# A change to a kernel

A Trainium2 kernel in Tile. Each change is traced through the code before it is run; then its result is given, and at the end why.

## The inputs

From the reference program:

~~~python
D_MODEL = 1024
BATCH = 1
SEQ = 512
DEPTH = 1
CHUNK = 64
EPS = 1e-6
A_HEADS = 8
A_DK = 128
A_DV = 256
CONV_W = 4
B_HEADS = 4
B_DK = 256
B_DV = 512
ROPE_BASE = 10000.0
D_FF = 4 * D_MODEL
A_QK = A_HEADS * A_DK
A_V = A_HEADS * A_DV
B_QK = B_HEADS * B_DK
B_V = B_HEADS * B_DV
IN_SIZES = (A_QK, A_QK, A_V, A_V, A_HEADS, A_HEADS, B_QK, B_QK, B_V, B_V, D_MODEL, D_MODEL)
D_IN = sum(IN_SIZES)
GRID_W = 64
HEAD_DIM = 64
NA_HEADS = 8
NA_KH_MAX = 8
NA_KW = 16
NA_QBLK = 16
NA_BAND = 2 * NA_KW
NA_W = NA_HEADS * HEAD_DIM
GQA_HEADS = 8
GQA_KV_HEADS = 2
GQA_QBLK = 128
ROPE_THETA = 10000.0
GQA_Q_W = GQA_HEADS * HEAD_DIM
GQA_KV_W = GQA_KV_HEADS * HEAD_DIM
MEM_TOKENS = 256
MEM_HEADS = 4
MEM_HEAD_DIM = 128
MEM_W = MEM_HEADS * MEM_HEAD_DIM
N_BRANCH = 3
BRANCH_WIDTH = 512
GATE_W = N_BRANCH * D_MODEL
IN_W = 3 * NA_W + GQA_Q_W + 2 * GQA_KV_W + MEM_W + GATE_W
N_EXPERTS = 16
EC_CAPACITY_FACTOR = 2
D_FF_EXPERT = 1024
LN_EPS = 1e-5
RMS_EPS = 1e-6
NEG_INF = -1e30
def setup_inputs(seed=0):
    out = dict(first_inputs(seed))
    for name, value in second_inputs(seed + 1).items():
        if name != "x":
            out[name + "_2"] = value
    return out
def setup_inputs(seed=0):
    import zlib
    import numpy as np
    out = dict(_drawn_inputs(seed))
    spreads = {}
    factors = {'b_gate_2': 8.0,
     'na_rpb_2': 8.0,
     'gqa_q_gain_2': 8.0,
     'gqa_k_gain_2': 8.0,
     'ln2_b_2': 2.75}
    for name, (base, spread) in spreads.items():
        noise = np.random.default_rng([zlib.crc32(name.encode()), seed]).standard_normal(out[name].shape)
        drawn = base * np.exp(spread * noise) if base else spread * noise
        out[name] = __import__('jax').numpy.asarray(drawn.astype(out[name].dtype))
    for name, factor in factors.items():
        out[name] = (out[name] * factor).astype(out[name].dtype)
    return out
~~~

## The kernel

This version passes the check below. Parts that the changes do not touch are left out, as marked.

~~~python
import math
from contextlib import ExitStack
from itertools import chain, islice as take
import numpy as np
import concourse.bass as bass
import concourse.tile as tile
from concourse import bacc, bass_utils, mybir
F32 = mybir.dt.float32
F32R = mybir.dt.float32r
I32 = mybir.dt.int32
U32 = mybir.dt.uint32
AF = mybir.ActivationFunctionType
OP = mybir.AluOpType
AX = mybir.AxisListType
PSUM = bass.MemoryType.PSUM
P = 128
D = 1024
T = 512
EPS = 1e-6
LN_EPS = 1e-5
ALPHA = 2.0 ** 0.25
NE = 16
CAP = 64
def units_t(w):
    k, n = w.shape
    return np.ascontiguousarray(
        w.reshape(k // 1024, 8, P, n // P, P).transpose(3, 0, 2, 1, 4)
    ).reshape(n // P, k // 1024, P, 1024)
def units_o(w, kb=2):
    k, n = w.shape
    c = 1024 // kb
    return np.ascontiguousarray(
        w.reshape(k // (kb * P), kb, P, n // c, c).transpose(3, 0, 2, 1, 4)
    ).reshape(n // c, k // (kb * P), P, 1024)
def cols(v):
    return np.ascontiguousarray(np.asarray(v).reshape(-1, P).T)
# ... lines 37 to 137 left out
class Builder:
    def __init__(self, tc, d, out, dump=None):
        self.tc, self.nc, self.d, self.out = tc, tc.nc, d, out
        self.dump = dump or (lambda name, ap: None)
    def load(self, pool, name, shape, src=None, eng=None, dtype=F32, tag=None, bufs=None):
        t = pool.tile(shape, dtype, name=name, tag=tag or name, bufs=bufs)
        src = self.d[name] if src is None else src
        dst = t if len(shape) == len(src.shape) else t.rearrange(
            {3: "p a b -> p (a b)", 4: "p a b c -> p (a b c)"}[len(shape)])
        (eng or self.nc.scalar).dma_start(dst, src)
        return t
    def unit(self, src, pool=None, bufs=None):
        nc = self.nc
        if pool is not None:
            raw = self.wp.tile([P, 1024], F32, name="raw", tag="raw", bufs=self.RAW)
            nc.sync.dma_start(raw, src)
            hi = pool.tile([P, 1024], F32R, name="rhi", tag="rhi", bufs=bufs)
            lo = pool.tile([P, 1024], F32R, name="rlo", tag="rlo", bufs=bufs)
# ... lines 156 to 158 left out
        raw = self.wp.tile([P, n], F32, name="raw", tag="raw", bufs=self.RAW)
        nc.sync.dma_start(raw, src)
        hi = self.wp.tile([P, n], F32R, name="whi", tag="whi", bufs=self.SPL)
        nc.scalar.copy(hi, raw)
        lo = self.wp.tile([P, n], F32R, name="wlo", tag="wlo", bufs=self.SPL)
# ... lines 164 to 166 left out
    def mm3(self, ps, a, b, start, stop):
        mm = self.nc.tensor.matmul
        mm(ps, a[0], b[0], start=start, stop=False)
        mm(ps, a[0], b[1], start=False, stop=False)
        mm(ps, a[1], b[0], start=False, stop=stop)
    @staticmethod
    def blk(x, k):
        return tuple(t[k] if isinstance(t, list) else t[:, k] for t in x)
    def proj_t(self, srcs, x, n=T):
        ps = self.pp.tile([P, T], F32, name="mm", tag="mm")[:, :n]
        for g, src in enumerate(srcs):
            hi, lo = self.unit(src)
            for k in range(8):
                s = slice(k * P, k * P + P)
                self.mm3(ps, (hi[:, s], lo[:, s]), self.blk(x, g * 8 + k), g == 0 and k == 0,
                         g == len(srcs) - 1 and k == 7)
        return ps
    @staticmethod
    def tok(x, k, tb):
        return tuple(t[tb][:, k] if isinstance(t, list) else t[:, k, tb * P:tb * P + P] for t in x)
    def proj_o(self, srcs, x, k0=0, kb=2, nt=4, last=True):
        n = 1024 // kb
        ps = [self.pp.tile([P, T], F32, name="mm", tag="mm")[:, :n] for _ in range(nt)]
        for g, src in enumerate(srcs):
            hi, lo = self.unit(src)
            for tb in range(nt):
                for k in range(kb):
                    s = slice(k * n, k * n + n)
                    kk = k0 + g * kb + k
                    self.mm3(ps[tb], self.tok(x, kk, tb), (hi[:, s], lo[:, s]),
                             g == 0 and k == 0, g == len(srcs) - 1 and k == kb - 1)
        return ps
    def rsqrt(self, src, n):
        nc = self.nc
        v = nc.vector
        i0 = self.sm.tile([P, n], I32, name="rsi", tag="rsi")
        y = self.sm.tile([P, n], F32, name="rsy", tag="rsy")
        a = self.sm.tile([P, n], F32, name="rsa", tag="rsa")
        v.tensor_scalar(i0, src.bitcast(I32), 1, None, op0=OP.logical_shift_right)
        v.tensor_scalar(y.bitcast(I32), i0, -1.0, float(0x5F3759DF), op0=OP.mult, op1=OP.add)
        if n == 1:
            half = self.sm.tile([P, 1], F32, name="rsh", tag="rsh")
# ... lines 209 to 217 left out
    def split(self, hi, lo, full):
        self.nc.scalar.copy(hi, full)
        self.nc.vector.tensor_tensor(lo, full, hi.bitcast(F32), OP.subtract)
    def rows_rstd(self, x, n, eps, mean):
        nc = self.nc
        ss = self.sm.tile([P, 4], F32, name="ss", tag="ss")
        for tb in range(4):
            j = self.wk.tile([P, 1024], F32, name="junk", tag="junk", bufs=1)
            nc.scalar.activation(j[:, :n], x[:, tb], AF.Square, accum_out=ss[:, tb:tb + 1])
        nc.vector.tensor_scalar(ss, ss, 1.0 / mean, eps, op0=OP.mult, op1=OP.add)
        return self.rsqrt(ss, 4)
    def layer1(self):
# ... lines 230 to 232 left out
        with tc.tile_pool(name="l1c", bufs=1, reuse_waits="tile") as cp:
            xn = cp.tile([P, 8, T], F32R, name="xnhi"), cp.tile([P, 8, T], F32R, name="xnlo")
            with tc.tile_pool(name="xin", bufs=1, side="right", reuse_waits="tile") as xp:
# ... lines 236 to 239 left out
                self.wbh = [cp.tile([P, 8, 16], F32R, name="wb" + c) for c in "hl"]
                for tb in (0, 2):
                    ss = self.sm.tile([P, 2], F32, name="ssx", tag="ssx")
                    for j in range(2):
                        t = self.wk.tile([P, 1024], F32, name="junk", tag="junk", bufs=1)
# ... lines 245 to 253 left out
            oa_d = self.dp.tile([P, 16, T], F32, name="oa_d")
            gate_d = self.dp.tile([P, 16, T], F32, name="gate_d")
            zb_d = self.dp.tile([P, 16, T], F32, name="zb_d")
            ob_d = self.dp.tile([P, 16, T], F32, name="ob_d")
            ya_d = self.dp.tile([P, 8, T], F32, name="ya_d")
            side = self.side_units(xn, gate_d, zb_d)
            self.rv = {h: cp.tile([P, 4, T], F32, name="rv", tag="rv", bufs=2) for h in range(2)}
            with tc.tile_pool(name="oan", bufs=1, reuse_waits="tile") as op:
# ... lines 262 to 264 left out
            bp = brb.enter_context(tc.tile_pool(name="brb", bufs=1, side="right", reuse_waits="tile"))
            near = self.near(bp, 4)
            self.retention(xn, ncols, ob_d, near, zb_d, side, cp)
            ob = self.spooled(brb.enter_context(
                tc.tile_pool(name="brb2", bufs=1, side="right", reuse_waits="tile")), ob_d, 12, near)
# ... lines 270 to 275 left out
        def late(name):
            return self.late.enter_context(
                tc.tile_pool(name=name, bufs=1, side="right", reuse_waits="tile"))
        with tc.tile_pool(name="l1m", bufs=1, reuse_waits="tile") as cp:
            mg = cp.tile([P, 8, T], F32R, name="mghi"), cp.tile([P, 8, T], F32R, name="mglo")
            def merge_in(i, ps):
                def get(src, tag):
                    t = self.wk.tile([P, T], F32, name=tag, tag=tag, bufs=2)
                    nc.gpsimd.dma_start(t, src)
                    return t
                ga, gb, ya = get(gate_d[:, i], "cy"), get(gate_d[:, 8 + i], "ct"), get(ya_d[:, i], "sd")
                v.scalar_tensor_tensor(ya, ga, 1.0, ya, op0=OP.add, op1=OP.mult)
                v.scalar_tensor_tensor(gb, gb, 1.0, ps, op0=OP.add, op1=OP.mult)
                v.tensor_tensor(ya, ya, gb, OP.add)
                act.activation(mg[0][:, i], ya, AF.Copy, scale=0.5)
                v.scalar_tensor_tensor(mg[1][:, i], ya, 0.5, mg[0][:, i].bitcast(F32),
                                       op0=OP.mult, op1=OP.subtract)
# ... lines 293 to 297 left out
            x1 = cp.tile([P, 4, D], F32, name="x1")
            self.x2_d = self.dp.tile([T, D], F32, name="x2_d")
            self.mk = lp.tile([P, 4, 256], F32, name="mk")
            self.mv = lp.tile([P, 2, T], F32, name="mv")
# ... lines 302 to 304 left out
            self.x2t = lp.tile([P, 8, T], F32R, name="x2hi"), lp.tile([P, 8, T], F32R, name="x2lo")
            self.mlp(x1, mg)
    def branch_a(self, xn, oa_d, near, ya_d, side):
        w = self.d["w_bra"]
        with self.tc.tile_pool(name="bra", bufs=1, reuse_waits="tile") as bp:
            oa = self.spooled(bp, oa_d, 14, near)
            for _ in side:
                pass
            for i in range(8):
                self.to_dram(ya_d[:, i], self.proj_t([w[i, 0], w[i, 1]], oa))
    def to_dram(self, dst, ps):
        t = self.wk.tile([P, T], F32, name="sd", tag="sd", bufs=2)
        self.nc.scalar.copy(t, ps)
        self.nc.gpsimd.dma_start(dst, t)
    def spooled(self, pool, src, n, near=((), ())):
        nc = self.nc
        out = [], []
        tiles = [[pool.tile([P, min(2, n - i), T], F32R, name="sp%s%d" % (c, i)) for c in "hl"]
                 for i in range(0, n, 2)]
        for i, (hi, lo) in enumerate(tiles):
            m = hi.shape[1]
            t = pool.tile([P, 2, T], F32, name="spraw", tag="spraw", bufs=3)[:, :m]
# ... lines 327 to 332 left out
    def near(self, pool, n):
        return [[pool.tile([P, T], F32R, name="near%s%d" % (c, i)) for i in range(n)] for c in "hl"]
    def put_block(self, dst, i, near, t):
        n = i - (dst.shape[1] - len(near[0]))
        if n < 0:
            self.nc.gpsimd.dma_start(dst[:, i], t)
        else:
            self.split(near[0][n], near[1][n], t)
    def mem_in(self, mem):
        for i in range(2):
            t = self.wp.tile([P, 4, 256], F32, name="raw", tag="raw", bufs=self.RAW)
            self.nc.sync.dma_start(t, self.d["memt"][:, i * 1024:i * 1024 + 1024].rearrange("p (a b) -> p a b", a=4))
            self.split(mem[0][:, 4 * i:4 * i + 4], mem[1][:, 4 * i:4 * i + 4], t)
    def row(self, pool, i, eng=None):
        t = pool.tile([P, D], F32, name="row%d" % i, tag="row%d" % i)
        (eng or self.nc.scalar).dma_start(t, self.d["n_rows"][i:i + 1, :].to_broadcast([P, D]))
        return t
    def sumsq(self, acc, parts):
        nc = self.nc
        s = self.sm.tile([P, len(parts)], F32, name="sq_p", tag="sq_p")
        for i, p in enumerate(parts):
            j = self.wk.tile([P, 1024], F32, name="junk", tag="junk", bufs=1)
            nc.scalar.activation(j[:, :p.shape[1]], p, AF.Square, accum_out=s[:, i:i + 1])
        if len(parts) == 2:
            nc.vector.tensor_tensor(acc, s[:, 0:1], s[:, 1:2], OP.add)
            return acc
        return s
    def rstd(self, parts, n, eps):
        nc = self.nc
        s = self.sm.tile([P, 1], F32, name="rst", tag="rst")
        s = self.sumsq(s, parts)
        nc.vector.tensor_scalar(s, s, 1.0 / n, eps, op0=OP.mult, op1=OP.add)
        return self.rsqrt(s, 1)
    def rows_to_cols(self, x, tb, dst):
        nc = self.nc
        ts = slice(tb * P, tb * P + P)
        for b in range(0, 8, 4):
            ps = self.pp.tile([P, T], F32, name="tp", tag="g").rearrange("p (b c) -> p b c", b=4)
            for j in range(4):
                nc.tensor.transpose(ps[:, j], x[:, (b + j) * P:(b + j) * P + P], self.ident)
            nc.scalar.copy(dst[0][:, b:b + 4, ts], ps)
            nc.vector.tensor_tensor(dst[1][:, b:b + 4, ts], ps, dst[0][:, b:b + 4, ts].bitcast(F32),
                                    OP.subtract)
    def resident(self, srcs, pool, bufs):
        return [self.unit(s, pool, bufs) for s in srcs]
    def out_tb(self, units, x, tb, n=512):
        ps = self.pp.tile([P, T], F32, name="mm", tag="mm")
        m = 2 * len(units)
        for kk in range(m):
            hi, lo = units[kk // 2]
            s = slice(kk % 2 * 512, kk % 2 * 512 + 512)
            self.mm3(ps, self.tok(x, kk, tb), (hi[:, s], lo[:, s]), kk == 0, kk == m - 1)
        return ps
    def mix1(self, mg, x1):
        nc, d = self.nc, self.d
        v = nc.vector
        with self.tc.tile_pool(name="mix", bufs=1, reuse_waits="tile") as mp:
            w = [self.resident([d["w_o"][c, g] for g in range(4)], mp, 8) for c in range(2)]
            post, pre = self.row(mp, 0), self.row(mp, 6)
            mem = mp.tile([P, 8, 256], F32R, name="memhi"), mp.tile([P, 8, 256], F32R, name="memlo")
# ... lines 393 to 395 left out
            for tb in range(4):
                ps = [self.out_tb(w[c], mg, tb) for c in range(2)]
                r = self.rstd(ps, float(D), EPS)
                for c in range(2):
                    s = slice(c * T, c * T + T)
                    t = self.wk.tile([P, T], F32, name="sd", tag="sd", bufs=2)
# ... lines 402 to 404 left out
                t = mp.tile([P, D], F32, name="hrow", tag="hrow", bufs=1)
# ... lines 406 to 411 left out
    def mlp(self, x1, hn):
        tc, nc, d = self.tc, self.nc, self.d
        v, act = nc.vector, nc.scalar
        with tc.tile_pool(name="mlp", bufs=1, reuse_waits="tile") as mp:
            ah, al = self.x2t
            acc = mp.tile([P, 4, D], F32, name="acc")
            post = self.row(mp, 1)
            for f in range(4):
                for i in range(8):
                    ps = self.proj_t([d["w_up"][f * 8 + i, 0]], hn)
                    t = self.wk.tile([P, T], F32, name="cy", tag="cy", bufs=2)
# ... lines 423 to 451 left out
    def retention(self, xn, ncols, ob_d, near, zb_d, side, cp):
        tc, nc, d = self.tc, self.nc, self.d
        with tc.tile_pool(name="ret", bufs=1, reuse_waits="tile") as rp:
            rope = self.load(rp, "rope", [P, 2, T])
            nbh = rp.tile([P, 16], F32, name="nbh")
# ... lines 457 to 460 left out
            for h in range(4):
                nxt = {}
                fill = [self.ret_proj(h + 1, xn, nxt, rp, rope)] if h < 3 else []
                if h in (1, 2):
                    self.rv[h + 1] = cp.tile([P, 4, T], F32, name="rv", tag="rv", bufs=2)
# ... lines 466 to 469 left out
    def ret_proj(self, h, xn, cur, rp, rope):
# ... lines 471 to 473 left out
        for n, base in (("q", 0), ("k", 8)):
            o = [[rp.tile([P, T], F32R, name="r%s%d%s" % (n, i, c)) for c in "hl"] for i in range(2)]
# ... lines 476 to 479 left out
            for i, (c1, c2, op) in enumerate(((cos, sin, OP.subtract), (sin, cos, OP.add))):
                t = [rp.tile([P, T], F32, name="rt", tag="rt", bufs=4) for _ in range(2)]
# ... lines 482 to 486 left out
    def ret_v(self, h, xn):
        ps = self.proj_o([self.d["w_vb"][h, g] for g in range(4)], xn)
        for tb in range(4):
            self.nc.scalar.copy(self.rv[h][:, tb], ps[tb])
        yield
    def ret_head(self, h, cur, ob_d, near, zb_d, rp, nbh):
# ... lines 493 to 496 left out
        for b in range(4):
            z = rp.tile([P, T], F32, name="rz", tag="rz", bufs=4)
            nc.gpsimd.dma_start(z, zb_d[:, 4 * h + b])
            zs.append(z)
        dec = rp.tile([P, T], F32, name="dec", tag="dec", bufs=2)
        nc.scalar.dma_start(dec, self.d["ret"][:, h * T:h * T + T])
        vs = [rp.tile([P, 4, T], F32R, name="rv" + c) for c in "hl"]
# ... lines 504 to 506 left out
        for i in range(4):
            n = T - i * P
            ps = pp.tile([P, T], F32, name="rs", tag="g")
# ... lines 510 to 512 left out
            t = rp.tile([P, T], F32, name="rt", tag="rt", bufs=4)
            v.tensor_tensor(t[:, :n], ps[:, :n], dec[:, :n], OP.mult)
            pt.append([rp.tile([P, T], F32R, name="pt%d%s" % (i, c)) for c in "hl"])
            self.split(pt[i][0][:, :n], pt[i][1][:, :n], t[:, :n])
        yield
        o = rp.tile([P, 4, T], F32, name="ro", tag="ro", bufs=1)
        for j in range(4):
            ps = pp.tile([P, T], F32, name="rp", tag="g")
# ... lines 521 to 529 left out
        for b in range(4):
            ps = pp.tile([P, T], F32, name="rt_p", tag="g")
            for j in range(4):
                pe.transpose(ps[:, j * P:j * P + P], o[:, j, b * P:b * P + P], self.ident)
            t = self.wk.tile([P, T], F32, name="sd", tag="sd", bufs=2)
# ... lines 535 to 537 left out
    def side_units(self, xn, gate_d, zb_d):
        nc, d = self.nc, self.d
        for i in range(32):
            ps = self.proj_t([(d["w_gb"] if i < 16 else d["w_gate"])[i % 16, 0]], xn)
            t = self.wk.tile([P, T], F32, name="sd", tag="sd", bufs=2)
            nc.scalar.activation(t, ps, AF.Tanh, scale=0.5)
            if i < 16:
                nc.vector.scalar_tensor_tensor(t, t, 1.0, ps, op0=OP.add, op1=OP.mult)
            nc.gpsimd.dma_start((zb_d if i < 16 else gate_d)[:, i % 16], t)
            yield
    def gdn(self, xn, ncols, oa_d, near, side):
        tc, nc, d, pp = self.tc, self.nc, self.d, self.pp
        v, act, pe = nc.vector, nc.scalar, nc.tensor
        NT = 4
        with tc.tile_pool(name="gdn", bufs=1, reuse_waits="tile") as gp:
            adt = gp.tile([P, 16], F32, name="adt")
# ... lines 554 to 560 left out
            nah = gp.tile([P, 2], F32, name="nah")
            v.tensor_scalar(nah, ncols[:, 0:2], 0.5, None, op0=OP.mult)
            ones = gp.tile([P, P], F32, name="ones")
            v.memset(ones, 1.0)
            zero = gp.tile([P, T], F32, name="sq", tag="sq")
            v.memset(zero, 0.0)
            l_d = [self.dp.tile([NT, P * P + P], F32, name="l_d%d" % i) for i in range(2)]
            t_d = [self.dp.tile([NT, P * P + P], F32, name="t_d%d" % i) for i in range(2)]
            for t in t_d:
                nc.gpsimd.dma_start(self.whole(t), zero.rearrange("p (t c) -> p t c", t=NT))
            g_d = self.dp.tile([8, T], F32, name="g_d")
            wbh = self.wbh
            bps = pp.tile([P, T], F32, name="bd", tag="mm")[:16]
            for k in range(8):
                self.mm3(bps, (wbh[0][:, k], wbh[1][:, k]), (xn[0][:, k], xn[1][:, k]), k == 0, k == 7)
            bds = gp.tile([16, T], F32, name="bds")
            act.copy(bds, bps)
            bd = pp.tile([P, T], F32, name="bdt", tag="g")
# ... lines 579 to 581 left out
            def sm(name):
                return gp.tile([P, 8, NT], F32, name=name)
# ... lines 584 to 587 left out
            ea = gp.tile([P, 8], F32, name="ea")
# ... lines 589 to 601 left out
            gps = pp.tile([P, T], F32, name="gps", tag="g")
            pe.matmul(gps[:, 0:32], cum, gf, start=True, stop=True)
            pe.matmul(gps[:, 32:64], ones, gf, start=True, stop=True)
            gt = pp.tile([P, T], F32, name="gt", tag="g")[:8]
            for tb in range(NT):
                pe.matmul(gt[:, tb * P:tb * P + P], g[:, :, tb], cum, start=True, stop=True)
            gts = gp.tile([8, T], F32, name="gts")
# ... lines 609 to 635 left out
    def merge(main, fill, every):
        n = 0
        for _ in main:
            n += 1
            if n % every == 0:
                next(fill, None)
        for _ in fill:
            pass
    def gdn_proj(self, h, xn, cur, gp, cw):
        d = self.d
        cur["kq"] = kq = gp.tile([P, 2, T], F32, name="kq", tag="kq", bufs=2)
        cur["v"] = vv = gp.tile([P, 2, T], F32, name="v", tag="v", bufs=2)
        cur["zs"] = []
        for u, dst in ((8 + h, kq[:, 0]), (h, kq[:, 1]), (16 + 2 * h, vv[:, 0]), (17 + 2 * h, vv[:, 1])):
            self.conv_silu(self.proj_t([d["w_qkvz"][u, 0]], xn), cw[:, u], dst)
            yield
    def gdn_z(self, h, xn, cur, gp):
        nc, d = self.nc, self.d
        for e in range(2):
            zp = self.proj_t([d["w_qkvz"][32 + 2 * h + e, 0]], xn)
            zt = self.wk.tile([P, T], F32, name="ct", tag="ct", bufs=2)
            nc.scalar.activation(zt, zp, AF.Tanh, scale=0.5)
            zs = gp.tile([P, T], F32, name="zs", tag="zs", bufs=2)
            nc.vector.scalar_tensor_tensor(zs, zt, 1.0, zp, op0=OP.add, op1=OP.mult)
            cur["zs"].append(zs)
            yield
    def conv_silu(self, ps, cwb, out, bufs=2):
        v, act = self.nc.vector, self.nc.scalar
        y = self.wk.tile([P, T], F32, name="cy", tag="cy", bufs=bufs)
        t = self.wk.tile([P, T], F32, name="ct", tag="ct", bufs=bufs)
        act.activation(y, ps, AF.Copy, scale=cwb[:, 3:4])
        for s in (1, 2, 3):
            v.scalar_tensor_tensor(y[:, s:], ps[:, :T - s], cwb[:, 3 - s:4 - s], y[:, s:],
                                   op0=OP.mult, op1=OP.add)
        act.activation(t, y, AF.Tanh)
        v.scalar_tensor_tensor(out, t, 1.0, y, op0=OP.add, op1=OP.mult)
    @staticmethod
    def whole(t):
        return bass.AP(tensor=t.tensor, offset=t.offset, ap=[[P, P], [P * P + P, 4], [1, P]])
    def gdn_head(self, h, cur, oa_d, near, gp, cw, nah, dmask, lev, eye, ones, beta, gc, egc, egl, ld,
# ... lines 676 to 678 left out
        NT = 4
        dk = 128
        ident = self.ident
        def tl(name, shape, bufs=1):
            return gp.tile(shape, F32, name=name, tag=name, bufs=bufs)
        def ps4(name):
            return pp.tile([P, T], F32, name=name, tag="g").rearrange("p (t c) -> p t c", t=NT)
        def bc(col, n):
            return col.unsqueeze(2).to_broadcast([P, NT, n])
        kq, vv = cur["kq"], cur["v"]
        k, q = kq[:, 0], kq[:, 1]
        gb = tl("gb", [P, NT, P], 2)
# ... lines 691 to 694 left out
        ss = self.sm.tile([P, 8], F32, name="ss8", tag="ss8")
        for tb in range(NT):
            j = self.wk.tile([P, 1024], F32, name="junk", tag="junk", bufs=1)
# ... lines 698 to 700 left out
        st = pp.tile([P, T], F32, name="st", tag="g")
# ... lines 702 to 723 left out
        for tb in range(NT):
            if tb % 2 == 0:
                kk = pp.tile([P, T], F32, name="kk", tag="g").rearrange("p (t a c) -> p t a c", t=2, a=2)
# ... lines 727 to 733 left out
        def diag(t):
            return bass.AP(tensor=t.tensor, offset=t.offset, ap=[[16 * P + 16, 32], [P, 16], [1, 16]])
# ... lines 736 to 792 left out
        for tb in range(NT):
            if tb % 2 == 0:
                ups = pp.tile([P, T], F32, name="ups", tag="g")
# ... lines 796 to 808 left out
        S = None
        for tb in range(NT):
            po = pp.tile([P, T], F32, name="po", tag="g")
# ... lines 812 to 817 left out
            if tb < 3:
                ps2 = pp.tile([P, T], F32, name="ps2", tag="g")[:, :256]
# ... lines 820 to 829 left out
            S = S2
            yield
        ss = self.sm.tile([P, 4], F32, name="ss", tag="ss")
        for tb in range(NT):
            j = self.wk.tile([P, 1024], F32, name="junk", tag="junk", bufs=1)
# ... lines 835 to 843 left out
        for e in range(2):
# ... lines 845 to 847 left out
            oa = self.wk.tile([P, T], F32, name="sd", tag="sd", bufs=2)
# ... lines 849 to 852 left out
    def layer2(self):
        tc, nc, d = self.tc, self.nc, self.d
        v = nc.vector
        with tc.tile_pool(name="l2", bufs=1, reuse_waits="tile") as cp:
            y_d = self.dp.tile([P, 12, T], F32, name="y_d")
            gate_d = self.dp.tile([P, 24, T], F32, name="gate2_d")
# ... lines 859 to 864 left out
            with tc.tile_pool(name="yt", bufs=1, reuse_waits="tile") as bp:
# ... lines 866 to 870 left out
                self.acc = self.right("acc").tile([P, 4, D], F32, name="acc")
                self.x3_d = self.dp.tile([T, D], F32, name="x3_d")
                for tb in range(4):
                    nc.gpsimd.dma_start(self.acc[:, tb], self.x2_d[tb * P:tb * P + P])
                mp = self.late.enter_context(
                    tc.tile_pool(name="mg2", bufs=1, side="right", reuse_waits="tile"))
                mg = tuple(zip(*[[mp.tile([P, 8, P], F32R, name="mg%s%d" % (c, tb)) for c in "hl"]
# ... lines 878 to 883 left out
    def right(self, name):
        return self.keep.enter_context(self.tc.tile_pool(name=name, bufs=1, side="right", reuse_waits="tile"))
    def attention(self, yt, gates):
# ... lines 887 to 889 left out
        with tc.tile_pool(name="att", bufs=1, reuse_waits="tile") as ap:
            self.ap = ap
            cur = {}
            with tc.tile_pool(name="na", bufs=1, reuse_waits="tile") as self.np:
# ... lines 894 to 897 left out
            with tc.tile_pool(name="gqa", bufs=1, reuse_waits="tile") as self.np:
# ... lines 899 to 901 left out
    def na_proj(self, x, cur):
        nc, d, ap = self.nc, self.d, self.ap
        q = cur["nq"] = self.np.tile([P, 4, T], F32, name="nq")
        k = cur["nk"] = self.np.tile([P, 4, T], F32, name="nk")
        vb = cur["nv"] = self.np.tile([P, 8, T], F32, name="nv")
        vd = self.dp.tile([T, T], F32, name="vna_d")
        ps = self.proj_o([d["v_v"][0, g] for g in range(4)], x)
        for tb in range(4):
            t = self.wk.tile([P, T], F32, name="sd", tag="sd", bufs=2)
# ... lines 911 to 925 left out
    def softmax_tail(self, p, sums, n):
        nc = self.nc
        r = self.sm.tile([P, n], F32, name="smr%d" % n, tag="smr%d" % n)
        nc.vector.reciprocal(r, sums)
        for i in range(n):
            nc.vector.tensor_scalar(p[:, i], p[:, i], r[:, i:i + 1], None, op0=OP.mult)
    def out_rows(self, y_d, blk, ps, view=None):
        nc = self.nc
        o = t = self.wk.tile([P, T], F32, name="sd", tag="sd", bufs=2)
        if view:
            o, ps = view(t), ps.rearrange("p (c r q) -> p c r q", r=8, c=4)
        nc.scalar.copy(o, ps)
        self.put_block(y_d, blk, self.ynear, t)
    def na_heads(self, j, cur, yt):
# ... lines 940 to 943 left out
        pv = pp.tile([P, T], F32, name="npv", tag="g")
        for o in range(2):
            h = 2 * j + o
            rows = slice(o * 64, o * 64 + 64)
            bias = self.np.tile([P, 3, 256], F32, name="nb", tag="nb", bufs=2)
            nc.gpsimd.dma_start(bias.rearrange("p a b -> p (a b)"), self.d["nabias"][h])
            p = ap.tile([P, 4, 256], F32, name="np", tag="np", bufs=2)
            mx = self.sm.tile([P, 4], F32, name="nmx", tag="nmx")
            sums = self.sm.tile([P, 4], F32, name="nsum", tag="nsum")
            for cb in range(4):
                if cb % 2 == 0:
                    ps = pp.tile([P, T], F32, name="ns", tag="g").rearrange("p (a c) -> p a c", a=2)
# ... lines 956 to 968 left out
            pt = self.np.tile([P, 2, T], F32, name="npt", tag="npt", bufs=2)
            for hf in range(2):
                tp = pp.tile([P, T], F32, name="ntp", tag="g")
# ... lines 972 to 981 left out
    def gqa_proj(self, x, cur):
        nc, d, ap, np_ = self.nc, self.d, self.ap, self.np
        v, act, pe = nc.vector, nc.scalar, nc.tensor
        raw = np_.tile([P, 4, 10, 64], F32, name="gqk")
        vg = cur["gv"] = ap.tile([P, 4, 2, 64], F32, name="gv")
        qt = cur["gq"] = ap.tile([P, 8, T], F32R, name="gq")
        kt = cur["gk"] = ap.tile([P, 4, T], F32R, name="gk")
        gain = np_.tile([P, 10, 64], F32, name="gains")
# ... lines 990 to 1001 left out
        ms = np_.tile([P, 40], F32, name="gms")
        for tb in range(4):
            j = self.wk.tile([P, 1024], F32, name="junk", tag="junk", bufs=1)[:, :640]
# ... lines 1005 to 1010 left out
        for tb in range(4):
# ... lines 1012 to 1018 left out
            m = [np_.tile([P, 10, 32], F32, name="gm", tag="gm", bufs=4) for _ in range(4)]
# ... lines 1020 to 1025 left out
            parts = np_.tile([P, 12, 2, 64], F32R, name="gparts", tag="gparts")
# ... lines 1027 to 1034 left out
            for i in range(3):
                tp = self.pp.tile([P, T], F32, name="gqp", tag="g")
# ... lines 1037 to 1041 left out
    def gqa_heads(self, j, cur, yt):
        nc, pp, ap = self.nc, self.pp, self.ap
        v, act, pe = nc.vector, nc.scalar, nc.tensor
        pts = [self.np.tile([P, 4, T], F32, name="gpt", tag="gpt", bufs=4) for _ in range(2)]
        for qb in range(4):
            qs = slice(qb * P, qb * P + P)
            for o in range(2):
                ps = pp.tile([P, T], F32, name="gs", tag="g")
                for i in range(2):
                    pe.matmul(ps, cur["gq"][:, 2 * j + o, qs], cur["gk"][:, 2 * o + i], start=i == 0, stop=i == 1)
                nm = self.sm.tile([P, 1], F32, name="gnm", tag="gnm")
                sums = self.sm.tile([P, 1], F32, name="gsum", tag="gsum")
                v.tensor_reduce(nm, ps, AX.X, OP.max, negate=True)
                p = self.np.tile([P, 1, T], F32, name="gp", tag="gp", bufs=3)
                act.activation(p[:, 0], ps, AF.Exp, bias=nm, accum_out=sums)
                self.softmax_tail(p, sums, 1)
                tp = pp.tile([P, T], F32, name="gtp", tag="g")
# ... lines 1059 to 1062 left out
        pv = pp.tile([P, T], F32, name="gpv", tag="g")
# ... lines 1064 to 1069 left out
    def qm_proj(self, x, cur):
        q = cur["mq"] = self.np.tile([P, 4, T], F32, name="mq")
        for j in range(4):
            self.nc.scalar.activation(q[:, j], self.proj_t([self.d["v_qm"][j, 0]], x), AF.Copy,
                                      scale=128.0 ** -0.5)
            yield
    def mem_head(self, j, cur, yt):
        nc, pp, ap = self.nc, self.pp, self.ap
        v, act, pe = nc.vector, nc.scalar, nc.tensor
        p = ap.tile([P, 4, 256], F32, name="np", tag="np", bufs=2)
        nm = self.sm.tile([P, 4], F32, name="nmx", tag="nmx")
        sums = self.sm.tile([P, 4], F32, name="nsum", tag="nsum")
        for hf in range(2):
            ps = pp.tile([P, T], F32, name="ms", tag="g").rearrange("p (a c) -> p a c", a=2)
# ... lines 1084 to 1094 left out
        pv = pp.tile([P, T], F32, name="mpv", tag="g")
        for m in range(2):
            tp = pp.tile([P, T], F32, name="mtp", tag="g")
            for qb in range(4):
                pe.transpose(tp[:, qb * P:qb * P + P], p[:, qb, m * P:m * P + P], self.ident)
            pt = self.np.tile([P, T], F32, name="mpt", tag="mpt", bufs=2)
# ... lines 1101 to 1104 left out
    def gates2(self, x, gate_d, bg):
        nc, d = self.nc, self.d
        for i in [br * 8 + b for b in range(8) for br in range(3)]:
            ps = self.proj_t([d["v_gate"][i, 0]], x)
            t = self.wk.tile([P, T], F32, name="sd", tag="sd", bufs=2)
            nc.scalar.activation(t, ps, AF.Tanh, bias=bg[:, i:i + 1], scale=0.5)
            nc.gpsimd.dma_start(gate_d[:, i], t)
            yield
    def merge2(self, yt, gate_d, mg):
        tc, nc, d = self.tc, self.nc, self.d
        v, act = nc.vector, nc.scalar
        for pr in range(4):
            un = [self.unit(d["v_br"][pr, i]) for i in range(3)]
            for o in range(2):
                b = 2 * pr + o
                s = None
                for br in range(3):
                    ps = self.pp.tile([P, T], F32, name="mm", tag="mm")
# ... lines 1123 to 1128 left out
                    t = self.wk.tile([P, T], F32, name="g2", tag=("cy", "ct", "sd")[br], bufs=2)
# ... lines 1130 to 1139 left out
    def mean_rstd(self, st):
        v = self.nc.vector
        n = st.shape[1]
        ag = self.sm.tile([P, n, 2], F32, name="bag", tag="bag")
        for i in range(n):
            v.bn_aggr(ag[:, i], st[:, i].rearrange("p a b -> p (a b)"))
        ve = self.sm.tile([P, n], F32, name="bve", tag="bve")
        v.tensor_scalar(ve, ag[:, :, 1], LN_EPS, None, op0=OP.add)
        return ag[:, :, 0], self.rsqrt(ve, n)
    def mix2(self, mg):
        tc, nc, d = self.tc, self.nc, self.d
        v, act, pe = nc.vector, nc.scalar, nc.tensor
        self.afft = self.rt.tile([48, 256], F32, name="afft")
        v.memset(self.afft, 0.0)
        with tc.tile_pool(name="mix2", bufs=1, reuse_waits="tile") as mp:
# ... lines 1155 to 1158 left out
            st = mp.tile([P, 4, 2, 6], F32, name="st")
            lf = mp.tile([P, 4, 16], F32, name="lf")
# ... lines 1161 to 1164 left out
            lg = [self.pp.tile([P, T], F32, name="lg", tag="g") for _ in range(2)]
            lg = [lg[tb // 3][:, tb * 16:tb * 16 + 16] for tb in range(4)]
            norm = {}
            def logits(tb, h):
                tp = self.pp.tile([P, T], F32, name="tp", tag="g")
                for i in range(4):
                    c0 = h * T + i * P
                    pe.transpose(tp[:, i * P:i * P + P], self.acc[:, tb, c0:c0 + P], self.ident)
                xt = mp.tile([P, 4, P], F32, name="x3t", tag="x3t", bufs=3)
                act.copy(xt, tp.rearrange("p (a b) -> p a b", a=4))
                for i in range(4):
                    k = 4 * h + i
                    pe.matmul(lg[tb], xt[:, i], wg[:, k], start=k == 0, stop=k == 7)
            def add(tb, ps):
                x = self.acc[:, tb, T:]
                v.scalar_tensor_tensor(x, x, ALPHA, ps, op0=OP.mult, op1=OP.add)
                v.bn_stats(st[:, tb, 1], x)
                mu, r = self.mean_rstd(st[:, tb:tb + 1])
                nb = self.sm.tile([P, 1], F32, name="nb", tag="lnb")
                v.scalar_tensor_tensor(nb, mu, -1.0, r, op0=OP.mult, op1=OP.mult)
                norm[tb] = r, nb
            def fix(tb):
                r, nb = norm[tb]
                t = self.sm.tile([P, 16], F32, name="lt", tag="lt")
                v.scalar_tensor_tensor(t, cg, nb, cb, op0=OP.mult, op1=OP.add)
                v.scalar_tensor_tensor(lf[:, tb], lg[tb], r, t, op0=OP.mult, op1=OP.add)
            def rows(tb):
                x, (r, nb) = self.acc[:, tb], norm[tb]
                for h in range(2):
                    hs = slice(h * T, h * T + T)
                    act.activation(x[:, hs], x[:, hs], AF.Identity, bias=nb, scale=r)
                    (v if tb < 2 else nc.gpsimd).tensor_tensor(x[:, hs], x[:, hs], g[:, hs], OP.mult)
                    nc.gpsimd.tensor_tensor(x[:, hs], x[:, hs], b[:, hs], OP.add)
                nc.gpsimd.dma_start(self.x3_d[tb * P:tb * P + P], x)
# ... lines 1199 to 1214 left out
            nm = mp.tile([P, 4], F32, name="rnm")
            sums = mp.tile([P, 4], F32, name="rsum")
            af = mp.tile([P, 4, 16], F32, name="af")
# ... lines 1218 to 1225 left out
            tp = self.pp.tile([P, T], F32, name="tp", tag="g")
            for tb in range(4):
                rows = slice(tb // 2 * 32, tb // 2 * 32 + 16)
                c0 = tb % 2 * P
                pe.matmul(tp[rows, c0:c0 + P], af[:, tb], self.ident, start=True, stop=True)
            for i in range(2):
                rows = slice(i * 32, i * 32 + 16)
                v.tensor_copy(self.afft[rows], tp[rows, :256])
    def router(self, mp, wr, lc):
        v, pe = self.nc.vector, self.nc.tensor
        one = mp.tile([P, 1], F32, name="one")
        v.memset(one, 1.0)
        wg, wb = (mp.tile([P, 8, 16], F32, name="w" + c) for c in "gb")
        part = mp.tile([P, 2, 16], F32, name="part")
# ... lines 1240 to 1242 left out
        ps = self.pp.tile([P, T], F32, name="cc", tag="g")
        pe.matmul(ps[:, 0:32], one.to_broadcast([P, P]), part.rearrange("p a b -> p (a b)"), start=True, stop=True)
        c = mp.tile([P, 32], F32, name="cgb")
        v.tensor_copy(c, ps[:, 0:32])
        return wg, c[:, 0:16], c[:, 16:32]
    def slab(self):
        i = self.slabs % sum(self.RING)
        self.slabs += 1
        for pool, n in zip(self.ew, self.RING):
            if i < n:
                return pool.tile([P, 2048], F32, name="ew", tag="ew", bufs=n)
            i -= n
    def expert_weights(self, e):
        nc, d = self.nc, self.d
        wg, wd = [], []
        for k in range(8):
            wg.append(self.slab())
            nc.sync.dma_start(wg[k], d["w_gu"][e, k * P:k * P + P])
        for q in range(4):
            wd.append(self.slab().rearrange("p (two n) -> p two n", two=2))
            src = d["w_ed"][e, q * 256:q * 256 + 256].rearrange("(two p) n -> p two n", two=2)
            if e == NE - 1 and q == 3:
                for i in range(2):
                    nc.sync.dma_start(wd[q][:, i], src[:, i])
            else:
                nc.sync.dma_start(wd[q], src)
        return wg, wd
    def expert_rows(self, xp, pp, gi, pair):
        nc = self.nc
        xs = xp.tile([P, D], F32, name="xs", tag="xs")
        nc.gpsimd.indirect_dma_start(
            xs, None, self.x3_d, bass.IndirectOffsetOnAxis(ap=gi[:, pair:pair + 1], axis=0))
        xst = xp.tile([P, 8, P], F32, name="xst", tag="xst")
        for h in range(2):
            tp = pp.tile([P, T], F32, name="tp", tag="tp", bufs=3)
            for i in range(4):
                c0 = (4 * h + i) * P
                nc.tensor.transpose(tp[:, i * P:i * P + P], xs[:, c0:c0 + P], self.ident)
            nc.scalar.copy(xst[:, 4 * h:4 * h + 4], tp.rearrange("p (a b) -> p a b", a=4))
        return xst
    def top_tokens(self, xp, pp, flip, other):
        nc = self.nc
        v, pe = nc.vector, nc.tensor
        vals = xp.tile([48, 2, CAP], F32, name="vals")
        idx = xp.tile([48, CAP], U32, name="idx")
        off = xp.tile([48, 1], F32, name="off")
# ... lines 1289 to 1291 left out
        def find(r, src):
            s = slice(r * 8, r * 8 + 8)
            v.max_index(idx[:, s], vals[:, 0, s], src)
            nc.gpsimd.tensor_scalar(vals[:, 1, s], idx[:, s], off, None, op0=OP.add)
# ... lines 1296 to 1305 left out
        ps = pp.tile([P, T], F32, name="rt", tag="tp", bufs=3)
        ps2 = pp.tile([P, T], F32, name="rt", tag="tp", bufs=3)
        late = xp.tile([64, 2, 16], F32, name="late")
        for i in range(2):
            pe.matmul(ps2[:64, 64 + i * 16:80 + i * 16], vals[32:48, i], self.ident[32:48, 32:48],
                      start=True, stop=True)
        v.tensor_copy(late.rearrange("p a b -> p (a b)"), ps2[:64, 64:96])
        for o in range(2):
            rows = slice(o * 64, o * 64 + 64)
            for i in range(2):
                pe.matmul(ps[rows, i * 8:i * 8 + 8], vals[:16, i], self.ident[:16, o:16:2], start=True, stop=True)
        for o in range(2):
            rows = slice(o * 64, o * 64 + 64)
            pe.matmul(ps2[rows, 0:16], flip[:, rows], late[:, :, o::2], start=True, stop=True)
        for o in range(2):
            rows = slice(o * 64, o * 64 + 64)
            for i in range(2):
                pe.matmul(ps[rows, 16 + i * 16:32 + i * 16], vals[:16, i], self.ident[:16, :16], start=True, stop=True)
        pe.matmul(ps2[:, 16:48], flip, late.rearrange("p a b -> p (a b)"), start=True, stop=True)
        rv = xp.tile([P, 48], F32, name="rv")
        t = xp.tile([P, 2, 16], F32, name="pick")
        gi = xp.tile([P, 8], I32, name="gi")
        gate = xp.tile([P, 16], F32, name="gate")
        idf = xp.tile([P, 16], F32, name="idf")
        si = xp.tile([P, 1], I32, name="si")
        def merged(out, c, n):
            val, num = slice(c, c + n), slice(c + n, c + 2 * n)
            v.tensor_copy(rv[:, c:c + 2 * n], ps2[:, c:c + 2 * n])
            v.tensor_tensor(t[:, 0, :n], ps[:, val], rv[:, val], OP.is_ge)
            v.tensor_tensor(t[:, 1, :n], ps[:, num], rv[:, num], OP.subtract)
            v.tensor_tensor(t[:, 0, :n], t[:, 0, :n], t[:, 1, :n], OP.mult)
            v.tensor_tensor(out, t[:, 0, :n], rv[:, num], OP.add)
# ... lines 1338 to 1344 left out
    def experts(self):
# ... lines 1346 to 1348 left out
        with ExitStack() as pools:
            def pool(name, **kw):
                return pools.enter_context(tc.tile_pool(name=name, bufs=1, reuse_waits="tile", **kw))
            w2, sp, w3, xp, w5, w6 = (pool(n) for n in ("ew2", "exs", "ew3", "ex", "ew5", "ew6"))
            w4 = pool("ew4", side="right")
            pp = pools.enter_context(tc.tile_pool(name="ps4", bufs=1, space=PSUM))
            self.ew += [w6, w2, w4, w3, w5]
            self.slabs = 0
            iota = self.load(sp, "iota", [P, T], eng=nc.sync)
            flip = self.load(sp, "flip", [64, P], eng=nc.sync)
            gate, idf, gi, si = self.top_tokens(
                sp, pp, flip, xp.tile([48, 256], F32, name="afft2", tag="at"))
            ws = [self.expert_weights(0)]
            xsts = [self.expert_rows(xp, pp, gi, 0)]
            for e in range(NE):
                oh = xp.tile([P, T], F32 if e == NE - 1 else F32R, name="oh", tag="oh")
                v.tensor_scalar(oh, iota, idf[:, e:e + 1], None, op0=OP.is_equal)
                wg, wd = ws.pop(0)
                if e < NE - 1:
                    ws.append(self.expert_weights(e + 1))
                if e == NE - 1:
                    fin, own, half, own_ps = self.final_rows(xp, pp, oh, g2, b2, spare)
                sl = slice(e % 2 * 64, e % 2 * 64 + 64)
                hg = pp.tile([P, T], F32, name="hg", tag="hg", bufs=2)
                hu = pp.tile([P, T], F32, name="hu", tag="hu", bufs=2)
# ... lines 1374 to 1381 left out
                if e % 2 and e < NE - 1:
                    xsts.append(self.expert_rows(xp, pp, gi, (e + 1) // 2))
                if e == NE - 6:
                    rows = self.final_weights()
                    spare = self.slab()
                    pm = spare[:, 3 * T + 256:].rearrange("p (a b) -> p a b", a=2)
                    nc.gpsimd.dma_start(pm, d["pairs"])
                if e == NE - 3:
                    g2, b2 = self.spread(pp, *rows)
                sg = xp.tile([P, T], F32, name="sg", tag="sg")
                act.activation(sg, hg, AF.Silu)
                v.tensor_tensor(sg, sg, hu, OP.mult)
                tp = pp.tile([P, T], F32, name="tp", tag="tp", bufs=3)
                for i in range(4):
                    pe.transpose(tp[:, i * P:i * P + P], sg[:, i * P:i * P + P], self.ident)
                at = xp.tile([P, 4, P], F32, name="at", tag="at")
                act.copy(at, tp.rearrange("p (a b) -> p a b", a=4))
                dn = pp.tile([P, T], F32, name="dn", tag="dn")
# ... lines 1400 to 1405 left out
                if e == NE - 1:
                    self.last_rows(xp, pp, dn, gate[:, e:e + 1], si, pm, half, fin, own_ps)
                    break
                yh = xp.tile([P, T], F32R, name="yh", tag="at")
                yl = xp.tile([P, T], F32R, name="yl", tag="sg")
                act.activation(yh, dn, AF.Copy, scale=gate[:, e:e + 1])
                v.scalar_tensor_tensor(yl, dn, gate[:, e:e + 1], yh.bitcast(F32), op0=OP.mult, op1=OP.subtract)
                for tb in range(4):
                    for o in range(2):
                        hf = slice(o * 64, o * 64 + 64)
                        ps = pp.tile([P, T], F32, name="sc", tag="tp", bufs=3)
                        pe.matmul(ps, oh[hf, tb * P:tb * P + P], yh[hf], start=True, stop=False)
                        pe.matmul(ps, oh[hf, tb * P:tb * P + P], yl[hf], start=False, stop=True)
                        dst = acc[:, tb, o * T:o * T + T]
                        v.scalar_tensor_tensor(dst, dst, 1.0 if e else ALPHA, ps, op0=OP.mult, op1=OP.add)
    def final_weights(self):
        gb = self.slab()
        rows = gb[:4, 3 * T:]
        self.nc.gpsimd.dma_start(rows, self.d["n_rows"][4:6].rearrange("a (b c) -> (a b) c", b=2))
        return gb, rows
    def spread(self, pp, gb, rows):
        nc = self.nc
        for i in range(4):
            ps = pp.tile([P, T], F32, name="tp", tag="tp", bufs=3)
            nc.tensor.matmul(ps, self.ident[:4, i:i + 1].to_broadcast([4, P]), rows, start=True, stop=True)
            nc.scalar.copy(gb[:, i * T:i * T + T], ps)
        return gb[:, :D], gb[:, D:]
    def final_rows(self, xp, pp, oh, g, b, sp):
        nc = self.nc
        v, act, pe = nc.vector, nc.scalar, nc.tensor
        acc = self.acc
        def bank():
            return pp.tile([P, T], F32, name="tp", tag="tp", bufs=3)
# ... lines 1439 to 1445 left out
        def own(k):
            tb, o = divmod(k, 2)
            pe.matmul(own_ps[o * 64:o * 64 + 64], oht[:, tb],
                      acc[:, tb, o * T:o * T + T], start=tb == 0, stop=tb == 3)
# ... lines 1450 to 1452 left out
        st = xp.tile([P, 4, 2, 6], F32, name="fst")
# ... lines 1454 to 1457 left out
        nb = xp.tile([P, 4], F32, name="fnb")
        v.scalar_tensor_tensor(nb, mu, -1.0, r, op0=OP.mult, op1=OP.mult)
        fin = []
        for tb in range(4):
            if tb % 2 == 0:
                fin.append(self.slab().rearrange("p (a b) -> p a b", a=2))
            f = fin[-1][:, tb % 2]
            act.activation(f, acc[:, tb], AF.Identity, bias=nb[:, tb:tb + 1], scale=r[:, tb:tb + 1])
            v.tensor_tensor(f, f, g, OP.mult)
            nc.gpsimd.tensor_tensor(f, f, b, OP.add)
        return fin, own, half, own_ps
    def last_rows(self, xp, pp, dn, gate, si, pm, half, fin, own):
        nc = self.nc
        v, act, pe = nc.vector, nc.scalar, nc.tensor
        for tb in range(4):
            nc.sync.dma_start(self.out[tb * P:tb * P + P], fin[tb // 2][:, tb % 2])
        z = xp.tile([P, T], F32, name="z", tag="sg")
        act.copy(z, own)
        v.scalar_tensor_tensor(z, dn, gate, z, op0=OP.mult, op1=OP.add)
        zg = xp.tile([P, T], F32, name="zg", tag="at")
        nc.gpsimd.tensor_tensor(zg, z, half[:, 0], OP.mult)
        st = xp.tile([P, 6], F32, name="zst")
        ag = xp.tile([P, 2], F32, name="zag")
        v.bn_stats(st, z)
        v.bn_aggr(ag, st)
        ps = pp.tile([P, T], F32, name="tp", tag="tp", bufs=3)
        pe.matmul(ps[:, 0:2], pm[:, 0], ag, start=True, stop=True)
        pe.matmul(ps[:, 2:3], pm[:, 1], ag[:, 0:1], start=True, stop=True)
        q = xp.tile([P, 4], F32, name="zq")
        v.tensor_copy(q[:, 0:3], ps[:, 0:3])
        v.scalar_tensor_tensor(q[:, 3:4], q[:, 2:3], q[:, 2:3], q[:, 1:2], op0=OP.mult, op1=OP.add)
        v.tensor_scalar(q[:, 3:4], q[:, 3:4], LN_EPS, None, op0=OP.add)
        t = xp.tile([P, T], F32, name="zt", tag="oh")
# ... lines 1491 to 1497 left out
    def build(self):
        tc, nc = self.tc, self.nc
        self.RAW, self.SPL = 3, 3
        self.RING = 5, 3, 4, 4, 4, 1
        self.units = 0
        self.SIDE = (3, 3, 3, 2, 3, 2, 2, 2, 3)
        self.RSIDE = (2, 0, 0, 3)
        self.GATES = 5, 16
        with tc.tile_pool(name="const", bufs=1) as cp, \
                tc.tile_pool(name="small", bufs=4) as self.sm, \
                tc.tile_pool(name="dram", bufs=1, space=bass.MemoryType.DRAM) as self.dp, \
# ... lines 1509 to 1513 left out
    def dense(self):
        tc = self.tc
        with tc.tile_pool(name="psd", bufs=4, space=PSUM) as self.pp, \
                tc.tile_pool(name="wts", bufs=1, reuse_waits="tile") as self.wp, \
                ExitStack() as self.wkp:
            self.wk = self.wkp.enter_context(tc.tile_pool(name="work", bufs=1, reuse_waits="tile"))
            self.layer1()
            with self.late:
                self.dump("x2", self.x2_d)
                self.layer2()
                self.dump("x3", self.x3_d)
def build(arrays, dump=None):
    nc = bacc.Bacc("TRN2", target_bir_lowering=False, num_devices=1)
    d = {k: nc.dram_tensor(k, a.shape, mybir.dt.from_np(a.dtype), kind="ExternalInput").ap()
         for k, a in arrays.items()}
    out = nc.dram_tensor("out", (T, D), F32, kind="ExternalOutput").ap()
    with tile.TileContext(nc) as tc:
        b = Builder(tc, d, out, dump(nc) if dump else None)
        b.build()
    return nc
def kernel(**inputs):
    arrays = {**shape_constants(), **lay_out(inputs)}
    nc = build(arrays)
    r = bass_utils.run_bass_kernel_spmd(nc, [arrays], core_ids=[0])
    return r.results[0]["out"].reshape(1, T, D)
~~~

## The check

Each version is built for the chip and then run in the instruction-level simulator with its race detector on. The run must end, and the outputs must be finite and agree with the reference within bounds. A version can fail by a data race, a semaphore race, a deadlock, NaN or inf, wrong values, a read of memory that it has not written, or a refusal by the build. The simulator fills memory that was never written with NaN and refuses most reads of bytes that still belong to an earlier tile. Tile gives a tile its slot at its first write; tiles of one tag take their slots in the order in which the code first writes them, while other ready work may be reordered; a deadlock over slots is found when the kernel is built.

## Change 1, to the kernel above

~~~diff
--- before.py
+++ after.py
@@ -1245,13 +1245,11 @@
         c = mp.tile([P, 32], F32, name="cgb")
         v.tensor_copy(c, ps[:, 0:32])
         return wg, c[:, 0:16], c[:, 16:32]
-    def slab(self):
-        i = self.slabs % sum(self.RING)
-        self.slabs += 1
-        for pool, n in zip(self.ew, self.RING):
-            if i < n:
-                return pool.tile([P, 2048], F32, name="ew", tag="ew", bufs=n)
-            i -= n
+    def slab(self, keep=False):
+        pool, i = self.ring.pop(0)
+        if not keep:
+            self.ring.append((pool, i))
+        return pool.tile([P, 2048], F32, name="ew%d" % i, tag="ew%d" % i)
     def expert_weights(self, e):
         nc, d = self.nc, self.d
         wg, wd = [], []
@@ -1353,7 +1351,7 @@
             w4 = pool("ew4", side="right")
             pp = pools.enter_context(tc.tile_pool(name="ps4", bufs=1, space=PSUM))
             self.ew += [w6, w2, w4, w3, w5]
-            self.slabs = 0
+            self.ring = [(p, i) for p, n in zip(self.ew, self.RING) for i in range(n)]
             iota = self.load(sp, "iota", [P, T], eng=nc.sync)
             flip = self.load(sp, "flip", [64, P], eng=nc.sync)
             gate, idf, gi, si = self.top_tokens(
@@ -1383,7 +1381,7 @@
                     xsts.append(self.expert_rows(xp, pp, gi, (e + 1) // 2))
                 if e == NE - 6:
                     rows = self.final_weights()
-                    spare = self.slab()
+                    spare = self.slab(True)
                     pm = spare[:, 3 * T + 256:].rearrange("p (a b) -> p a b", a=2)
                     nc.gpsimd.dma_start(pm, d["pairs"])
                 if e == NE - 3:
@@ -1419,7 +1417,7 @@
                         dst = acc[:, tb, o * T:o * T + T]
                         v.scalar_tensor_tensor(dst, dst, 1.0 if e else ALPHA, ps, op0=OP.mult, op1=OP.add)
     def final_weights(self):
-        gb = self.slab()
+        gb = self.slab(True)
         rows = gb[:4, 3 * T:]
         self.nc.gpsimd.dma_start(rows, self.d["n_rows"][4:6].rearrange("a (b c) -> (a b) c", b=2))
         return gb, rows
@@ -1460,7 +1458,7 @@
         fin = []
         for tb in range(4):
             if tb % 2 == 0:
-                fin.append(self.slab().rearrange("p (a b) -> p a b", a=2))
+                fin.append(self.slab(True).rearrange("p (a b) -> p a b", a=2))
             f = fin[-1][:, tb % 2]
             act.activation(f, acc[:, tb], AF.Identity, bias=nb[:, tb:tb + 1], scale=r[:, tb:tb + 1])
             v.tensor_tensor(f, f, g, OP.mult)
~~~

### Trace

1. The diff, hunk by hunk.
- `slab`: the counter `self.slabs` and the shared tag `"ew"` with `bufs=n` give way to a list `self.ring` of `(pool, i)`. Each tile is now `[P, 2048]` F32 under tag `ew%d`, with the pool's own buffer count.
- `experts`: `self.slabs = 0` becomes a ring built from `zip(self.ew, self.RING)`.
- `experts` at `e == NE - 6`: `spare` is taken with `keep`, so its entry leaves the ring.
- `final_weights`: `gb` is taken with `keep`.
- `final_rows`: two `fin` slabs are taken with `keep`.
No shape, dtype, engine, PSUM bank or DMA changes.

2. Is the ring defined before its first use, with the right entries? `self.RING = 5, 3, 4, 4, 4, 1` sums to 21. `self.ew += [w6, w2, w4, w3, w5]` adds five pools to what the list held; its creation is left out. The comprehension stands after that line, and the first printed call is `expert_weights(0)`, later. The old `slab` zipped the same two sequences, so the pool order agrees: entries 0-4, 5-7, 8-11, 12-15, 16-19, 20. Within one pool `i` runs from 0 to n-1, so the tags are distinct. Closed by the position of the `self.ring =` line.

3. Does the space grow? A slab is 2048 * 4 = 8192 bytes per partition. Before, a pool held one tag with n slots; now it holds n tags with one slot each, provided the pool has `bufs=1`. The five local pools come from `tc.tile_pool(name=name, bufs=1, ...)`. The first pool is created in left-out lines; `right` also uses `bufs=1`, but whether it made this one is not shown. For the printed pools the bytes are equal: n * 8192 either way. Legality is unchanged, as every operand is the same slice of the same shape.

4. First trips. `expert_weights(0)` pops entries 0..11. At e=0, `expert_weights(1)` pops 12..20, then 0, 1, 2. Those last three hold expert 0's `wg[0..2]`, so their sync DMAs must wait until expert 0's gate and up matmuls have read them. Can those matmuls depend on something behind the waiting DMA? Expert 0's twelve loads were issued earlier on the sync queue, and `iota` and `flip` before them. The token rows come by gpsimd. Nothing that e=0 needs stands behind the stalled loads, so there is no cycle. The matmul lines are left out, but the loads they need are all earlier.

5. Middle trip before keeping. After experts 0..11 the pops number 144, and 144 % 21 = 18. Expert 11 took pops 132..143, entries 6..17. At e=10, `final_weights` then takes entry 18 and `spare` entry 19, both in the fifth pool. Their former tenants are pops 123 and 124; expert 10 took 120..131, so these are its `wg[3]` and `wg[4]`. Is the gpsimd DMA into `gb` waiting on work that comes later? The uses of `wg` in e=10 belong to the hidden lines after `hg` and `hu`, ahead of the `e == NE - 6` block. If any use stood later still, within e=10, it would need only loads already issued; the only gpsimd traffic placed ahead is earlier work. No cycle closes here.

6. With two entries removed the ring is 20, 0..17, 19 long. Is that too short for two experts of 12? Tracing it:
- e=11, expert 12: 20, 0..10. Entry 20 held expert 10's `wg[5]`; 0..5 held expert 10's `wg[6]`, `wg[7]` and its four `wd`; 6..10 held expert 11's `wg[0..4]`.
- e=12, expert 13: 11..17, 20, 0..3. Entries 11..13 held expert 11's `wg[5..7]`, 14..17 its `wd`; 20, 0..3 held expert 12's `wg[0..4]`.
- e=13, expert 14: 4..15. Entries 4..6 held expert 12's `wg[5..7]`, 7..10 its `wd`; 11..15 held expert 13's `wg[0..4]`.
- e=14, expert 15: 16, 17, 20, then 0..8. The first three held expert 13's `wg[5..7]`, 0..3 its `wd`, 4..8 expert 14's `wg[0..4]`.
Five loads of each set wait for the current expert's first five `wg` slabs. No load waits on its own expert or a later one, so the wait is a stall and not a deadlock.

7. Last trip. At e=15 no weights are fetched; `final_rows` pops entries 9 and 10. They held pops in expert 14's run 4..15, positions 5 and 6, that is `wg[5]` and `wg[6]`. Their readers belong to e=14. `act.activation(f, acc[:, tb], ...)` waits on these matmuls only. The question is whether a ScalarE instruction needed by them depends in turn on this activation. Program order puts all of e=14 ahead. Had these entries belonged to expert 15, the order would deserve doubt, since `final_rows` precedes its `hg` and `hu`. They do not.

8. Can a later pop overwrite a kept slab? `gb` is read in `spread` at e=13 and as `g2`, `b2` at e=15; `pm` in `last_rows`; `fin` by the output DMAs. `self.ring.append((pool, i))` is skipped under `keep`, so 18, 19, 9 and 10 never return. That also removes the possible wait of expert 13 on `gb`, which lives until e=15. Closed by `if not keep:`.

9. Unwritten bytes? `rows = gb[:4, 3 * T:]` is DMA-filled before `spread` reads it; `spread` writes all four 512-column blocks of `gb` before `final_rows` reads it. The write over `rows` at i=3 follows its matmul through `ps`. `pm` is written by its DMA. Other uses of `spare` are partly left out, but its tile and slice are the same. Each `fin` half is fully written from `acc[:, tb]` before the output DMA reads it.

10. Races? The tags carry Tile's dependencies on every reuse, and the sync DMAs wait for the former tile's readers. No manual semaphore is involved. The two half loads of `wd[3]` for expert 15 touch disjoint columns of one tile, entry 8.

11. Weighing. The riskiest new access is the fixed-slot reuse at the tail, expert 15 and `fin` over a ring shortened to 19; step 6's table and step 7 close it, since each tenant belongs to an expert earlier than the loaded one. What remains is the first pool's unseen buffer count and any unseen use of `self.slabs`; neither is shown to fail. The forecast is a pass.

Verdict before the run: it passes the check (chance of passing: 90 in 100).

### Result

The version passed the check.

## Why change 1 passed

A near version deadlocked:

~~~text
DeadlockException: Deadlock detected!
Tile oh_17810 (needed by I-17811, InstTensorScalarPtr from kernel.py::1365) is waiting for a slot of tag 'oh' (without tag= or offset=, a tile's tag is its name) of pool 'ex' (bufs=1); all of that tag's slots are held by oh_17658.
Tile xst_17722 (needed by I-17728, InstTensorCopy from kernel.py::1281) is waiting for a slot of tag 'xst' (without tag= or offset=, a tile's tag is its name) of pool 'ex' (bufs=1); all of that tag's slots are held by xst_17459.
[cut]
~~~

From that version to this one:

~~~diff
--- before.py
+++ after.py
@@ -1246,11 +1246,9 @@
         v.tensor_copy(c, ps[:, 0:32])
         return wg, c[:, 0:16], c[:, 16:32]
-    def slab(self):
-        i = self.slabs % sum(self.RING)
-        self.slabs += 1
-        for pool, n in zip(self.ew, self.RING):
-            if i < n:
-                return pool.tile([P, 2048], F32, name="ew%d" % i, tag="ew%d" % i)
-            i -= n
+    def slab(self, keep=False):
+        pool, i = self.ring.pop(0)
+        if not keep:
+            self.ring.append((pool, i))
+        return pool.tile([P, 2048], F32, name="ew%d" % i, tag="ew%d" % i)
     def expert_weights(self, e):
         nc, d = self.nc, self.d
@@ -1354,5 +1352,5 @@
             pp = pools.enter_context(tc.tile_pool(name="ps4", bufs=1, space=PSUM))
             self.ew += [w6, w2, w4, w3, w5]
-            self.slabs = 0
+            self.ring = [(p, i) for p, n in zip(self.ew, self.RING) for i in range(n)]
             iota = self.load(sp, "iota", [P, T], eng=nc.sync)
             flip = self.load(sp, "flip", [64, P], eng=nc.sync)
@@ -1384,5 +1382,5 @@
                 if e == NE - 6:
                     rows = self.final_weights()
-                    spare = self.slab()
+                    spare = self.slab(True)
                     pm = spare[:, 3 * T + 256:].rearrange("p (a b) -> p a b", a=2)
                     nc.gpsimd.dma_start(pm, d["pairs"])
@@ -1420,5 +1418,5 @@
                         v.scalar_tensor_tensor(dst, dst, 1.0 if e else ALPHA, ps, op0=OP.mult, op1=OP.add)
     def final_weights(self):
-        gb = self.slab()
+        gb = self.slab(True)
         rows = gb[:4, 3 * T:]
         self.nc.gpsimd.dma_start(rows, self.d["n_rows"][4:6].rearrange("a (b c) -> (a b) c", b=2))
@@ -1461,5 +1459,5 @@
         for tb in range(4):
             if tb % 2 == 0:
-                fin.append(self.slab().rearrange("p (a b) -> p a b", a=2))
+                fin.append(self.slab(True).rearrange("p (a b) -> p a b", a=2))
             f = fin[-1][:, tb % 2]
             act.activation(f, acc[:, tb], AF.Identity, bias=nb[:, tb:tb + 1], scale=r[:, tb:tb + 1])
~~~

The place most likely to break was `gb`, which stays live from e=10 until `final_rows` at e=15 reads it as `g2` and `b2`. In `slab`, `if not keep:` drops its slot from the ring, and `self.slab(True)` in `final_weights` and for `spare` asks for that.

The near version kept the fixed tags but rotated modulo 21. `gb` was pop 144, slot 18, and `spare` pop 145, slot 19. Expert 13 took pops 158..169. Its `wg[7]`, pop 165, was slot 18 again, and its `wd[0]`, pop 166, slot 19. The load of `wg[7]` waits for `gb`'s last reader at e=15, which needs `acc` after experts 13 and 14: a cycle.

The message is cut, and the part shown names only knock-on waits, `oh_17810` on `oh_17658` and `xst_17722` on `xst_17459`. They are likely expert 14's `oh` behind expert 13's, and the last row pair behind the one experts 12 and 13 use.

The kernel before the change also wrapped, but its shared `"ew"` tag had four slots there. Expert 13's late slabs could likely take slots that its own earlier `wg` slabs released (not run in isolation).

The rule comes from the message: a tile waits while all slots of its tag are held.

On a chip. No chip run of this version is shown, and a pass in the simulator leaves that open.

The trace in hindsight. Step 8 decided it: "removes the possible wait of expert 13 on `gb`". It found the hazard that the near version hit, though without the slot count, and step 11 ranked the tail reuse as riskiest instead.

Step 7 is false in "waits on these matmuls only". The activation also waits for `nb`, `r` and `acc[:, tb]`; the conclusion stands, since those come from work before it. The ring table in step 6 recounts correctly.

Steps 4, 5 and 7 rested partly on left-out matmul lines, and step 3 on the first pool's unseen buffer count. The pass settles that count's fit and any unseen use of `self.slabs`.

To carry over. When a shared multi-slot tag becomes one fixed tag per slot in a rotating ring, find each tile that outlives a turn of the ring and check that its slot leaves the rotation before a later load, needed by that tile's last reader, comes round to it.
